# A change to a kernel

A Trainium2 kernel in Tile. Each change is traced through the code before it is run; then its result is given, and at the end why.

## The reference

~~~python
import math
import jax, jax.numpy as jnp
from jax import lax
import numpy as np
D_MODEL = 1024
BATCH = 1
SEQ = 512
DEPTH = 2
DEC_BATCH = 1
DEC_SEQ = 1024
PAST_LEN = 128
N_HEADS = 8
N_KV_HEADS = 2
HEAD_DIM = 64
ATT_WIDTH = N_HEADS * HEAD_DIM
KV_WIDTH = N_KV_HEADS * HEAD_DIM
WINDOW = 128
BLOCK = 128
ROPE_DIM = HEAD_DIM // 4
ROPE_THETA = 500000.0
F_GROUPS = 4
F_GROUP_DIM = 128
F_WIDTH = F_GROUPS * F_GROUP_DIM
PLE_DIM = 256
EPS = 1e-6
SPLITS = [ATT_WIDTH, KV_WIDTH, KV_WIDTH, ATT_WIDTH, F_WIDTH, F_WIDTH, D_MODEL, D_MODEL]
IN_WIDTH = sum(SPLITS)
SPLIT_IDX = list(np.cumsum(SPLITS)[:-1])
kernel_name = "hybrid_window_gqa_fnet_gated_encoder"
def rmsnorm(x, g):
    xf = x.astype(jnp.float32)
    y = xf * lax.rsqrt(jnp.mean(xf * xf, axis=-1, keepdims=True) + EPS)
    return (y * g.astype(jnp.float32)).astype(x.dtype)
def partial_rope(x, pos):
    half = ROPE_DIM // 2
    inv_freq = ROPE_THETA ** (-jnp.arange(0, ROPE_DIM, 2, dtype=jnp.float32) / ROPE_DIM)
    ang = pos.astype(jnp.float32)[:, None] * inv_freq[None, :]
    cos = jnp.cos(ang)[None, :, None, :].astype(x.dtype)
    sin = jnp.sin(ang)[None, :, None, :].astype(x.dtype)
    x1 = x[..., :half]
    x2 = x[..., half:ROPE_DIM]
    return jnp.concatenate([x1 * cos - x2 * sin, x2 * cos + x1 * sin, x[..., ROPE_DIM:]], axis=-1)
def band_attention(q, k, v, sink):
    B, S = q.shape[0], q.shape[1]
    nb = S // BLOCK
    R = N_HEADS // N_KV_HEADS
    qb = q.reshape(B, nb, BLOCK, N_KV_HEADS, R, HEAD_DIM)
    pad = ((0, 0), (BLOCK, BLOCK), (0, 0), (0, 0))
    kp = jnp.pad(k, pad).reshape(B, nb + 2, BLOCK, N_KV_HEADS, HEAD_DIM)
    vp = jnp.pad(v, pad).reshape(B, nb + 2, BLOCK, N_KV_HEADS, HEAD_DIM)
    kw = jnp.concatenate([kp[:, :-2], kp[:, 1:-1], kp[:, 2:]], axis=2)
    vw = jnp.concatenate([vp[:, :-2], vp[:, 1:-1], vp[:, 2:]], axis=2)
    s = jnp.einsum('bnqgrd,bnkgd->bngrqk', qb, kw).astype(jnp.float32) * (1.0 / math.sqrt(HEAD_DIM))
    qi = jnp.arange(BLOCK)[:, None]
    ki = jnp.arange(3 * BLOCK)[None, :]
    rel = ki - BLOCK - qi
    jpos = jnp.arange(nb)[:, None, None] * BLOCK + (ki - BLOCK)[None]
    valid = (jnp.abs(rel)[None] <= WINDOW) & (jpos >= 0) & (jpos < S)
    s = jnp.where(valid[None, :, None, None], s, -1e30)
    sk = sink.astype(jnp.float32).reshape(N_KV_HEADS, R)[None, None, :, :, None, None]
    m = jnp.maximum(jnp.max(s, axis=-1, keepdims=True), sk)
    e = jnp.exp(s - m)
    pr = (e / (jnp.sum(e, axis=-1, keepdims=True) + jnp.exp(sk - m))).astype(v.dtype)
    o = jnp.einsum('bngrqk,bnkgd->bnqgrd', pr, vw)
    return o.reshape(B, S, ATT_WIDTH)
def fourier_mix(u, w_fmix):
    B, S = u.shape[0], u.shape[1]
    ug = u.reshape(B, S, F_GROUPS, F_GROUP_DIM).astype(jnp.float32)
    f = jnp.real(jnp.fft.fft2(ug, axes=(1, 3), norm='ortho')).astype(u.dtype)
    y = jnp.einsum('bsgc,gcd->bsgd', f, w_fmix)
    return y.reshape(B, S, F_WIDTH)
def trunk(x, p, ln1, w_in, sink, w_fmix, w_ao, w_fo, w_out, w_pe, ln_pg, w_pg, ln_f):
    B, S, _ = x.shape
    pos = jnp.arange(S)
    h = x
    for i in range(DEPTH):
        hn = rmsnorm(h, ln1[i])
        z = hn @ w_in[i]
        q, k, v, ga, uf, gf, mga, mgf = jnp.split(z, SPLIT_IDX, axis=-1)
        q = partial_rope(q.reshape(B, S, N_HEADS, HEAD_DIM), pos)
        k = partial_rope(k.reshape(B, S, N_KV_HEADS, HEAD_DIM), pos)
        v = v.reshape(B, S, N_KV_HEADS, HEAD_DIM)
        a = band_attention(q, k, v, sink[i]) * jax.nn.silu(ga)
        f = fourier_mix(uf, w_fmix[i]) * jax.nn.silu(gf)
        merged = jax.nn.sigmoid(mga) * (a @ w_ao[i]) + jax.nn.sigmoid(mgf) * (f @ w_fo[i])
        h = h + merged @ w_out[i]
        gate = jax.nn.sigmoid(rmsnorm(h, ln_pg[i]) @ w_pg[i])
        h = h + (p[i].astype(h.dtype) @ w_pe[i]) * gate
    return rmsnorm(h, ln_f)
def setup_inputs(seed: int = 0) -> dict:
    key = jax.random.key(seed)
    ks = jax.random.split(key, 16)
    f32 = jnp.float32
    nrm = lambda k, shape, scale: jax.random.normal(k, shape, f32) * scale
    return {
        "x_prompt": nrm(ks[0], (BATCH, SEQ, D_MODEL), 1.0),
        "x_sample": nrm(ks[1], (DEC_BATCH, DEC_SEQ, D_MODEL), 1.0),
        "p_prompt": nrm(ks[2], (DEPTH, BATCH, SEQ, PLE_DIM), 1.0),
        "p_sample": nrm(ks[3], (DEPTH, DEC_BATCH, DEC_SEQ, PLE_DIM), 1.0),
        "ln1": 1.0 + nrm(ks[4], (DEPTH, D_MODEL), 0.01),
        "w_in": nrm(ks[5], (DEPTH, D_MODEL, IN_WIDTH), D_MODEL ** -0.5),
        "sink": nrm(ks[6], (DEPTH, N_HEADS), 0.5),
        "w_fmix": nrm(ks[7], (DEPTH, F_GROUPS, F_GROUP_DIM, F_GROUP_DIM), F_GROUP_DIM ** -0.5),
        "w_ao": nrm(ks[8], (DEPTH, ATT_WIDTH, D_MODEL), ATT_WIDTH ** -0.5),
        "w_fo": nrm(ks[9], (DEPTH, F_WIDTH, D_MODEL), F_WIDTH ** -0.5),
        "w_out": nrm(ks[10], (DEPTH, D_MODEL, D_MODEL), 0.5 * D_MODEL ** -0.5),
        "w_pe": nrm(ks[11], (DEPTH, PLE_DIM, D_MODEL), 0.5 * PLE_DIM ** -0.5),
        "ln_pg": 1.0 + nrm(ks[12], (DEPTH, D_MODEL), 0.01),
        "w_pg": nrm(ks[13], (DEPTH, D_MODEL, D_MODEL), D_MODEL ** -0.5),
        "ln_f": 1.0 + nrm(ks[14], (D_MODEL,), 0.01),
    }
def reference(x_prompt, x_sample, p_prompt, p_sample, ln1, w_in, sink, w_fmix, w_ao, w_fo,
              w_out, w_pe, ln_pg, w_pg, ln_f):
    y_prompt = trunk(x_prompt, p_prompt, ln1, w_in, sink, w_fmix, w_ao, w_fo, w_out, w_pe, ln_pg, w_pg, ln_f)
    y_sample = trunk(x_sample, p_sample, ln1, w_in, sink, w_fmix, w_ao, w_fo, w_out, w_pe, ln_pg, w_pg, ln_f)
    return (y_prompt, y_sample)
_drawn_inputs = setup_inputs
def setup_inputs(seed=0):
    import zlib
    import numpy as np
    out = dict(_drawn_inputs(seed))
    spreads = {}
    factors = {'ln1': 8.0, 'sink': 8.0, 'ln_pg': 8.0, 'ln_f': 5.745}
    for name, (base, spread) in spreads.items():
        noise = np.random.default_rng([zlib.crc32(name.encode()), seed]).standard_normal(out[name].shape)
        drawn = base * np.exp(spread * noise) if base else spread * noise
        out[name] = __import__('jax').numpy.asarray(drawn.astype(out[name].dtype))
    for name, factor in factors.items():
        out[name] = (out[name] * factor).astype(out[name].dtype)
    return out
~~~

## The kernel

This version passes the check below. Parts that the changes do not touch are left out, as marked.

~~~python
import math
from contextlib import ExitStack
import numpy as np
import concourse.bass as bass
import concourse.tile as tile
from concourse import mybir
from concourse._compat import with_exitstack
F32 = mybir.dt.float32
F32R = mybir.dt.float32r
I32 = mybir.dt.int32
AF = mybir.ActivationFunctionType
ALU = mybir.AluOpType
PSUM = bass.MemoryType.PSUM
DRAM = bass.MemoryType.DRAM
P = 128
D = 1024
KD = D // P
DEPTH = 2
T = 512
SEQS = ((0, 512, (0,)), (1, 1024, (1, 2)))
CHUNK_SEQ = (0, 1, 1)
CHUNK_POS = (0, 0, 512)
NCH = 3
EPS = 1e-6
# ... lines 25 to 33 stand in the diff
    nc = tc.nc
    V, S, G, PE, SY = nc.vector, nc.scalar, nc.gpsimd, nc.tensor, nc.sync
    cpool = ctx.enter_context(tc.tile_pool(name="const", bufs=1))
    sb = ctx.enter_context(tc.tile_pool(name="sb", bufs=1))
    ps = ctx.enter_context(tc.tile_pool(name="ps", bufs=1, space=PSUM))
    dr = ctx.enter_context(tc.tile_pool(name="dr", bufs=1, space=DRAM))
    count, turn = [0], [0]
# ... lines 41 to 43 left out
    def sbt(shape, dt, tag, bufs=None):
        return sb.tile(shape, dt, tag=tag, name=nm(tag), bufs=bufs or BUFS[tag])
    def scr():
        return sbt([P, T], F32, "scr")
    def big(shape, dt=F32):
# ... lines 49 to 57 stand in the diff
        return t.bitcast(F32)
    def hi_lo(hi, lo, src, lo_eng):
        S.copy(hi, src)
        lo_eng.tensor_tensor(lo, src, f(hi), op=ALU.subtract)
    def halves(src, lo_eng):
        t = big([P, 2, T], F32R)
        hi_lo(t[:, 0, :], t[:, 1, :], src, lo_eng)
        return t
    def mm3_steps(out, ws, xs, each):
        n = len(ws)
        for i, ((wh, wl), (xh, xl)) in enumerate(zip(ws, xs)):
            PE.matmul(out, wh, xh, start=i == 0, stop=False)
            PE.matmul(out, wh, xl, start=False, stop=False)
            PE.matmul(out, wl, xh, start=False, stop=i == n - 1)
            if (i + 1) % each == 0 and i + 1 < n:
                yield
    def mm3(out, ws, xs):
        for _ in mm3_steps(out, ws, xs, len(ws)):
            pass
# ... lines 77 to 87 left out
    dftc_sb = cpool.tile([P, 2, 2, P], F32R, tag="dftc_sb", name="dftc_sb")
    alt_sb = cpool.tile([P, 2], F32R, tag="alt_sb", name="alt_sb")
    def late_constants():
        SY.dma_start(mask_sb, mask)
        SY.dma_start(sink_sb, sink.partition_broadcast(P))
        V.tensor_scalar_mul(nsink_sb, sink_sb, -1.0)
        raw = big([P, 2, P])
        SY.dma_start(raw, dftc)
        hi_lo(dftc_sb[:, :, 0, :], dftc_sb[:, :, 1, :], raw, V)
        raw = big([P, 2])
        SY.dma_start(raw, alt)
        V.tensor_copy(alt_sb, raw)
    H = [dram([KD, P, T], f"h{c}") for c in range(NCH)]
    Q = [dram([P, 8, T], f"q{c}") for c in range(NCH)]
    K = [dram([P, 2, 2, s[1]], f"k{s[0]}") for s in SEQS]
    VV = [dram([s[1] // P, P, 2 * P], f"v{s[0]}") for s in SEQS]
    U = [dram([4, P, s[1]], f"u{s[0]}") for s in SEQS]
# ... lines 105 to 157 stand in the diff
                    if k == 1:
                        yield
            yield from product(0, a, "B11", True)
            s1 = scr()
            S.copy(s1, a)
# ... lines 163 to 178 left out
            yield from product(5, b, "T4", False)
            V.tensor_tensor(s1, b, s1, op=ALU.add)
            finish(1, 0, s1, True)
            yield
            yield from product(6, c, "B22", False)
# ... lines 184 to 190 stand in the diff
    def tick():
        due = [e for e in late if e[0] <= 1]
        late[:] = [e for e in late if e[0] > 1]
        for e in late:
            e[0] -= 1
        for _, fn in due:
            fn()
    def split(h, gain, k):
        t = big([P, 2, T], F32R)
        g = ln_sb[:, gain, k : k + 1]
        S.activation(t[:, 0, :], h, AF.Copy, scale=g)
        V.scalar_tensor_tensor(t[:, 1, :], h, g, f(t[:, 0, :]), op0=ALU.mult, op1=ALU.subtract)
        return t[:, 0, :], t[:, 1, :]
    class Norm:
        def __init__(self):
            self.acc = None
        def add(self, h, eng=G):
            if self.acc is None:
                self.acc = scr()
                S.activation(self.acc, h, AF.Square)
            else:
                sq = scr()
                S.activation(sq, h, AF.Square)
                eng.tensor_tensor(self.acc, self.acc, sq, op=ALU.add)
        def stats(self):
            st = pst("misc")
            for j in range(4):
                PE.matmul(st[:, j : j + 1], self.acc[:, j * P : (j + 1) * P], mean_sb, start=True, stop=True)
            v, r, z = (sbt([P, 4], F32, "tiny") for _ in range(3))
            V.tensor_scalar(v, st[:, 0:4], EPS, None, op0=ALU.add)
            V.tensor_scalar(r.bitcast(I32), v.bitcast(I32), 1, None, op0=ALU.arith_shift_right)
            V.tensor_scalar(r.bitcast(I32), r.bitcast(I32), -1.0, float(0x5F3759DF), op0=ALU.mult, op1=ALU.add)
            for _ in range(3):
                V.scalar_tensor_tensor(z, r, -0.5, r, op0=ALU.mult, op1=ALU.mult)
                V.tensor_tensor(z, z, v, op=ALU.mult)
                V.scalar_tensor_tensor(r, z, 1.5, r, op0=ALU.add, op1=ALU.mult)
            self.r = r
        def scale(self):
            rb_ps, r = pst("misc"), self.r
            for j in range(4):
                PE.transpose(rb_ps[:, j * P : (j + 1) * P], r[:, j : j + 1].to_broadcast([P, P]), ident_sb)
            rb = scr()
            V.tensor_copy(rb, rb_ps)
            return rb
    def normed(h, k, gain, rb):
        V.scalar_tensor_tensor(h, h, ln_sb[:, gain, k : k + 1], rb, op0=ALU.mult, op1=ALU.mult)
    def two(t):
        return t[:, 0, :], t[:, 1, :]
    def pair_parts(x, b11, b12, b21, b22):
        t1, t2 = scr(), scr()
        x["B11"].append(two(halves(b11, V)))
        G.tensor_tensor(t1, b12, b11, op=ALU.subtract)
        G.tensor_tensor(t2, b22, t1, op=ALU.subtract)
        x["T2"].append(two(halves(t2, V)))
        x["T1"].append(two(halves(t1, V)))
        G.tensor_tensor(b12, b22, b12, op=ALU.subtract)
        x["T3"].append(two(halves(b12, V)))
        x["B21"].append(two(halves(b21, V)))
# ... lines 249 to 256 stand in the diff
                    normed(hs[j][i], k + 4 * j, gain, rbs[i])
            yield
            pair_parts(x, hs[0][0], hs[0][1], hs[1][0], hs[1][1])
            yield
# ... lines 261 to 274 stand in the diff
            s, pos = CHUNK_SEQ[c], CHUNK_POS[c]
            tp = pst("misc")
            for j in range(4):
                PE.transpose(tp[:, j * P : (j + 1) * P], a[:, j * P : (j + 1) * P], ident_sb)
            t = big([P, 4, 4, 64], F32R)
# ... lines 280 to 284 left out
        def finish(self, m, c, out, in_sbuf):
            s, pos = CHUNK_SEQ[c], CHUNK_POS[c]
            def copied():
                if in_sbuf:
                    return out
                a = scr()
# ... lines 291 to 297 stand in the diff
            elif m == MT_V:
# ... lines 299 to 308 stand in the diff
                b = scr()
                S.activation(b, out, AF.Tanh, scale=0.5)
                V.scalar_tensor_tensor(b, b, 1.0, out, op0=ALU.add, op1=ALU.mult)
                SY.dma_start(GU[c][m - MT_GA if m < MT_U else 4 + m - MT_GF], b)
            else:
# ... lines 314 to 408 stand in the diff
            pl, a = scr(), scr()
            SY.dma_start(pl, PL[c][m])
            V.tensor_tensor(a, out, rb[c], op=ALU.mult)
            S.activation(a, a, AF.Tanh, scale=0.5)
# ... lines 413 to 422 stand in the diff
                if m % 3 == 2:
                    S.activation(h, h, AF.Copy, scale=g)
                    G.tensor_tensor(o, h, r, op=ALU.mult)
# ... lines 426 to 473 stand in the diff
            SY.dma_start(raw, p[l, c].rearrange("k p t -> p k t"))
            return raw
        ws, raws = {}, []
        for k in range(2):
            raws.append(big([P, 2, T]))
            SY.dma_start(raws[-1], w_pe[l, k].rearrange("p (i d) -> p i d", i=2))
        raw = load(0)
# ... lines 481 to 486 left out
        for c in range(NCH):
            ts = [halves(raw[:, k, :], V) for k in range(2)]
            parts = [(t[:, 0, :], t[:, 1, :]) for t in ts]
            yield
            for m in range(KD):
                if m == 4 and c + 1 < NCH:
                    raw = load(c + 1)
                o = slice(m % 4 * P, m % 4 * P + P)
                out = pst("mm")
                mm3(out, [(ws[k, m // 4][:, 0, o], ws[k, m // 4][:, 1, o]) for k in range(2)], parts)
                a = scr()
                S.copy(a, out)
                SY.dma_start(PL[c][m], a)
                yield
# ... lines 501 to 506 stand in the diff
        def load(u):
            c, b, kv = units[u]
            s, (qb, k0, k1) = CHUNK_SEQ[c], window(c, b)
            if kv == 0:
                blocks[c, b] = {}
# ... lines 512 to 520 left out
        def scores(u):
            c, b, kv = units[u]
# ... lines 523 to 528 left out
            for i in range(4):
                head = 4 * kv + i
                sc = pst("sc")
# ... lines 532 to 535 left out
                pr, e = t[:, i % 2, :], slice(i, i + 1)
# ... lines 537 to 541 left out
                S.activation(pr, pr, AF.Exp, bias=nmx[:, e], scale=0.125, accum_out=rs[:, e])
                if i % 2:
                    yield
            V.tensor_tensor(es, sink_sb[:, l, 4 * kv : 4 * kv + 4], nmx, op=ALU.add)
            S.activation(es, es, AF.Exp)
# ... lines 547 to 564 stand in the diff
                    tp = pst("misc")
                    for i in range(4):
                        PE.transpose(tp[:, i * P : (i + 1) * P], probs[i][:, kt * P : (kt + 1) * P], ident_sb)
                    ts.append(halves(tp, V))
                    yield
                if kt:
                    for j in range(2):
                        PE.matmul(o, vw[:, kt - 1, kv * P : (kv + 1) * P], ts[kt - 1][:, j, :],
# ... lines 573 to 587 stand in the diff
        yield
        if slim:
            for u in range(len(units)):
                yield from scores(u)
# ... lines 592 to 605 left out
    def fourier(l, s):
        n_tok, chunks = SEQS[s][1], SEQS[s][2]
        half, quart = n_tok // 2, n_tok // 4
        n = n_tok // 512
        norm, tabs = 1.0 / math.sqrt(n_tok * P), (tab0, tab1)
        def load(g):
            u = big([P, n_tok])
            SY.dma_start(u, U[s][g])
            return u
        def fold(u):
            uf = big([P, 2, half])
# ... lines 617 to 620 left out
            us = []
            for i in range(2):
                t = big([P, 2, half], F32R)
                hi_lo(t[:, 0, :], t[:, 1, :], uf[:, i, :], V)
                us.append((t[:, 0, :], t[:, 1, :]))
            um = sbt([P, 2, 2], F32R, "tiny")
# ... lines 627 to 655 stand in the diff
            us, um = folded
            if g < 3:
                u = load(g + 1)
            ab = []
# ... lines 660 to 666 stand in the diff
                        PE.matmul(pm[:, j : j + 2 * P], uh, cw[i][:, :, gs], start=True, stop=False)
                        PE.matmul(pm[:, j : j + P], ul, cw[i][:, 0, gs], start=False, stop=True)
                    pv = pm[:, : 2 * n * P].rearrange("p (t h d) -> p t h d", t=n, h=2)
                    av = a[:, par * n * P : (par + 1) * n * P].rearrange("p (t d) -> p t d", t=n)
                    S.copy(av, pv[:, :, 1])
                    V.tensor_tensor(av, av, pv[:, :, 0], op=ALU.add)
                yield
                t = big([P, 2, 2 * n * P], F32R)
# ... lines 675 to 681 stand in the diff
            V.tensor_scalar_mul(am[:, 1:2], pm[:, 0:1], -norm)
            yield
            gus = []
            for c in chunks:
                gus.append(scr())
                SY.dma_start(gus[-1], GU[c][4 + g])
# ... lines 688 to 694 stand in the diff
                mm3(acc[i][:, :quart], wx, [(tab[i][:, 0, t, :], tab[i][:, 1, t, :]) for t in range(n)])
                if i == 0:
                    for t in range(n):
                        for j in range(2):
                            PE.matmul(acc[0][:, quart : quart + 2], wx[t][j], alt_sb,
# ... lines 700 to 728 left out
    def chain(*gens):
        for g in gens:
            yield from g
    def run(main, others):
        n, due = 0, 0.0
        aux, start, rate = others.pop(0) if others else (iter(()), 0, 0.0)
        for _ in main:
            n += 1
            if others and n == others[0][1]:
                for _ in aux:
                    pass
                aux, start, rate = others.pop(0)
            if n >= start:
                due += rate
                while due >= 1.0:
                    due -= 1.0
# ... lines 745 to 808 stand in the diff
    mask[:, 2] = np.where(i[None, :] <= i[:, None], 0.0, -1e30)
    def cs(a, n, scale):
        a = a % n
        w = 2.0 * np.pi * a / n
        c = np.where((4 * a) % n == 0, np.round(np.cos(w)), np.cos(w))
# ... lines 814 to 816 left out
    def table(n_tok):
        n, quart = n_tok // 512, n_tok // 4
        out = np.zeros((P, 4, n, quart), np.float64)
        scale = 1.0 / math.sqrt(n_tok * P)
        for par in range(2):
# ... lines 822 to 827 left out
    return dict(
        rope=rope.astype(f32), ident=np.eye(P, dtype=f32), mask=mask.reshape(P, 3 * P), dftc=dftc,
        tab0=table(512), tab1=table(1024), alt=alt.astype(f32),
    )
def _columns():
    heads = [h for i in range(4) for h in (i, 4 + i)]
# ... lines 834 to 840 stand in the diff
def kernel(**inputs):
    import concourse.bacc as bacc
    from concourse.bass_utils import run_bass_kernel_spmd
    a = {k: np.asarray(v) for k, v in inputs.items()}
    cols, perm = _columns()
    def chunks(prompt, sample):
# ... lines 847 to 849 left out
    def tiles(w):
        d, k, m = w.shape
        return np.ascontiguousarray(w.reshape(d, k // P, P, m // P, P).transpose(0, 3, 2, 1, 4))
    arrays = dict(
        x=chunks(a["x_prompt"][0], a["x_sample"][0]),
        p=chunks(a["p_prompt"][:, 0], a["p_sample"][:, 0]),
        w_in=tiles(a["w_in"][:, :, cols]),
        w_af=tiles(np.concatenate([a["w_ao"][:, perm], a["w_fo"]], axis=1)),
        w_out=tiles(a["w_out"]), w_pe=a["w_pe"].reshape(DEPTH, 2, P, D), w_pg=tiles(a["w_pg"]),
        w_fm=np.ascontiguousarray(a["w_fmix"].transpose(0, 2, 1, 3)),
# ... lines 860 to 875 left out
~~~

## The check

Each version is built for the chip and then run in the instruction-level simulator with its race detector on. The run must end, and the outputs must be finite and agree with the reference within bounds. A version can fail by a data race, a semaphore race, a deadlock, NaN or inf, wrong values, a read of memory that it has not written, or a refusal by the build. The simulator fills memory that was never written with NaN and refuses most reads of bytes that still belong to an earlier tile. Tile gives a tile its slot at its first write; tiles of one tag take their slots in the order in which the code first writes them, while other ready work may be reordered; a deadlock over slots is found when the kernel is built.

## Change 1, to the kernel above

~~~diff
--- before.py
+++ after.py
@@ -25,9 +25,8 @@
 MT_K, MT_V, MT_Q, MT_GA, MT_U, MT_GF, MT_G = 0, 1, 2, 6, 10, 14, 18
 NMT = 34
 PAIR = (1, 2)
-ORDER = (1, 2, 0)
 BUFS = dict(act=45, scr=16, tiny=12, stat=20)
-PS_BUFS = dict(mm=3, sc=2, o=2, misc=1)
+PS_BUFS = dict(mm=3, sc=2, o=1, misc=2)
 @with_exitstack
 def trunk(ctx: ExitStack, tc: tile.TileContext, x, p, w_in, w_af, w_out, w_pe, w_pg, w_fm,
           ln, sink, rope, ident, mask, dftc, tab0, tab1, alt, y):
@@ -49,9 +48,11 @@
         return sbt(shape, dt, "act")
     def pst(tag):
         return ps.tile([P, T], F32, tag=tag, name=nm(tag), bufs=PS_BUFS[tag])
+    def any_ps():
+        turn[0] += 1
+        return pst(("mm", "sc", "mm", "sc", "mm", "o")[turn[0] % 6])
     def mm_ps():
-        turn[0] += 1
-        return pst(("mm", "sc", "o", "mm", "sc", "o", "mm")[turn[0] % 7])
+        return pst("mm")
     def dram(shape, name):
         return dr.tile(shape, F32, tag=name, name=name)
     def f(t):
@@ -105,53 +106,68 @@
     GU = [dram([8, P, T], f"gu{c}") for c in range(NCH)]
     GT = [dram([2 * KD, P, T], f"gt{c}") for c in range(NCH)]
     FX = [dram([P, 8, T], f"fx{c}") for c in range(NCH)]
+    CW = dram([P, 2, 2, 4 * P], "cw")
+    TAB = [dram([P, 4, 2, s[1] // 512, s[1] // 4], f"tab{s[0]}") for s in SEQS]
     PL = [dram([KD, P, T], f"pl{c}") for c in range(NCH)]
-    def load_w(src, pieces=((4, G), (4, G))):
-        raw = big([P, KD, P])
-        out, at = [None] * KD, 0
-        t = [big([P, 2, 4, P], F32R) for _ in range(2)]
-        for n, eng in pieces:
-            r, q = slice(at, at + n), slice(at % 4, at % 4 + n)
-            SY.dma_start(raw[:, r], src[:, r])
-            hi_lo(t[at // 4][:, 0, q], t[at // 4][:, 1, q], raw[:, r], eng)
-            at += n
-        return [(t[k // 4][:, 0, k % 4, :], t[k // 4][:, 1, k % 4, :]) for k in range(KD)]
+    class Weights:
+        def __init__(self, sources, engs):
+            self.sources, self.engs, self.raw, self.w, self.at = sources, engs, {}, {}, 0
+        def load(self, i):
+            if i < len(self.sources):
+                self.raw[i] = big([P, KD, P])
+                for r in (slice(0, 4), slice(4, 8)):
+                    SY.dma_start(self.raw[i][:, r], self.sources[i][:, r])
+        def split(self, i):
+            if i < len(self.sources):
+                self.w[i] = []
+                for r, eng in zip((slice(0, 4), slice(4, 8)), self.engs):
+                    t = big([P, 2, 4, P], F32R)
+                    hi_lo(t[:, 0], t[:, 1], self.raw[i][:, r], eng)
+                    self.w[i] += [(t[:, 0, k, :], t[:, 1, k, :]) for k in range(4)]
+        def start(self):
+            self.load(0)
+            self.load(1)
+            self.split(0)
+        def get(self):
+            i = self.at
+            self.at += 1
+            self.load(i + 2)
+            self.split(i + 1)
+            return self.w.pop(i)
     class Pair:
         ORDER = ("A11", "S2", "S1", "S3", "A12", "A22", "S4")
-        LEAD = 2
-        def __init__(self, src0, src1):
-            r0, r1 = big([P, KD, P]), big([P, KD, P])
-            SY.dma_start(r0, src0)
-            SY.dma_start(r1, src1)
-            self.a = dict(A11=r0[:, :4], A12=r0[:, 4:], A21=r1[:, :4], A22=r1[:, 4:])
-            self.w = {}
-        def prepare(self, i):
-            a, name = self.a, self.ORDER[i]
-            if name == "S2":
-                a["S1"], a["S2"] = sbt([P, 4, P], F32, "scr"), sbt([P, 4, P], F32, "scr")
-                G.tensor_tensor(a["S1"], a["A21"], a["A22"], op=ALU.add)
-                G.tensor_tensor(a["S2"], a["S1"], a["A11"], op=ALU.subtract)
-            elif name == "S3":
-                a["S3"] = sbt([P, 4, P], F32, "scr")
-                G.tensor_tensor(a["S3"], a["A11"], a["A21"], op=ALU.subtract)
-            elif name == "S4":
-                a["S4"] = a["S2"]
-                G.tensor_tensor(a["S4"], a["A12"], a["S2"], op=ALU.subtract)
-            t = big([P, 2, 4, P], F32R)
-            hi_lo(t[:, 0], t[:, 1], a[name], V if i % 2 else G)
-            self.w[name] = [(t[:, 0, k, :], t[:, 1, k, :]) for k in range(4)]
-        def steps(self, x, finish, following):
+        def __init__(self, sources):
+            self.sources, self.a, self.w = sources, {}, {}
+        def load(self, p):
+            if 2 * p < len(self.sources):
+                r0, r1 = big([P, KD, P]), big([P, KD, P])
+                SY.dma_start(r0, self.sources[2 * p])
+                SY.dma_start(r1, self.sources[2 * p + 1])
+                self.a[p] = dict(A11=r0[:, :4], A12=r0[:, 4:], A21=r1[:, :4], A22=r1[:, 4:])
+        def prepare(self, n):
+            for b in range(len(self.w), min(n + 1, 7 * (len(self.sources) // 2))):
+                p, i = divmod(b, 7)
+                a, name = self.a[p], self.ORDER[i]
+                if name == "S2":
+                    a["S1"], a["S2"] = sbt([P, 4, P], F32, "scr"), sbt([P, 4, P], F32, "scr")
+                    G.tensor_tensor(a["S1"], a["A21"], a["A22"], op=ALU.add)
+                    G.tensor_tensor(a["S2"], a["S1"], a["A11"], op=ALU.subtract)
+                elif name == "S3":
+                    a["S3"] = sbt([P, 4, P], F32, "scr")
+                    G.tensor_tensor(a["S3"], a["A11"], a["A21"], op=ALU.subtract)
+                elif name == "S4":
+                    a["S4"] = a["S2"]
+                    G.tensor_tensor(a["S4"], a["A12"], a["S2"], op=ALU.subtract)
+                t = big([P, 2, 4, P], F32R)
+                hi_lo(t[:, 0], t[:, 1], a[name], V if i % 2 else G)
+                self.w[b] = [(t[:, 0, k, :], t[:, 1, k, :]) for k in range(4)]
+        def steps(self, p, x, finish, lead):
             a, b, c = pst("mm"), pst("mm"), pst("mm")
-            nxt = None
             def product(i, bank, xs, first):
-                nonlocal nxt
-                if i == 3 and following is not None:
-                    nxt = following()
-                if i + self.LEAD < 7:
-                    self.prepare(i + self.LEAD)
-                elif nxt is not None:
-                    nxt.prepare(i + self.LEAD - 7)
-                for k, ((wh, wl), (xh, xl)) in enumerate(zip(self.w[self.ORDER[i]], x[xs])):
+                if i == 2:
+                    self.load(p + 1)
+                self.prepare(7 * p + i + lead)
+                for k, ((wh, wl), (xh, xl)) in enumerate(zip(self.w[7 * p + i], x[xs])):
                     for n, (w, v) in enumerate(((wh, xh), (wh, xl), (wl, xh))):
                         PE.matmul(bank, w, v, start=first and k == 0 and n == 0, stop=k == 3 and n == 2,
                                   skip_group_check=True)
@@ -184,7 +200,6 @@
             V.tensor_tensor(q, c, q, op=ALU.add)
             finish(0, 1, q, True)
             yield
-            return nxt
     late = []
     def after(n, fn):
         late.append([n, fn])
@@ -249,8 +264,8 @@
         G.tensor_tensor(b21, b21, t2, op=ALU.subtract)
         x["T4"].append(two(halves(b21, V)))
         x["B22"].append(two(halves(b22, V)))
-    def pair_normed(x, gain, rbs, tile):
-        for k in range(4):
+    def pair_normed(x, gain, rbs, tile, rows):
+        for k in rows:
             hs = [[tile(i, kk) for i in range(2)] for kk in (k, k + 4)]
             for j in range(2):
                 for i in range(2):
@@ -261,14 +276,16 @@
     class Projection:
         def __init__(self, l, chunks):
             self.rope = {}
-            for c in chunks:
-                self.rope[c] = big([P, 2, T])
-                SY.dma_start(self.rope[c], rope[:, :, CHUNK_POS[c] : CHUNK_POS[c] + T].rearrange("i p t -> p i t"))
-        def roped(self, out, c):
+            for i in range(2):
+                for c in chunks:
+                    self.rope[c, i] = big([P, 2, T])
+                    at = slice(CHUNK_POS[c], CHUNK_POS[c] + T)
+                    SY.dma_start(self.rope[c, i], rope[i, :, :, at].rearrange("i p t -> p i t"))
+        def roped(self, out, c, i):
             a, b = scr(), scr()
-            V.tensor_tensor(a, out, self.rope[c][:, 0, :], op=ALU.mult)
-            V.stream_shuffle(b, out, [i + 8 if i < 8 else i - 8 if i < 16 else i for i in range(32)])
-            G.tensor_tensor(b, b, self.rope[c][:, 1, :], op=ALU.mult)
+            V.tensor_tensor(a, out, self.rope[c, i][:, 0, :], op=ALU.mult)
+            V.stream_shuffle(b, out, [j ^ 8 if i else j ^ 1 for j in range(32)])
+            G.tensor_tensor(b, b, self.rope[c, i][:, 1, :], op=ALU.mult)
             V.tensor_tensor(a, a, b, op=ALU.add)
             return halves(a, V)
         def transposed(self, a, c):
@@ -291,7 +308,7 @@
                 S.copy(a, out)
                 return a
             if m == MT_K:
-                t = self.roped(out, c)
+                t = self.roped(out, c, 0)
                 for r in (0, 64):
                     for kv in range(2):
                         SY.dma_start(K[s][r : r + 64, kv, :, pos : pos + T], f(t)[64 * kv : 64 * kv + 64])
@@ -299,10 +316,10 @@
                 a = copied()
                 after(1, lambda: self.transposed(a, c))
             elif m < MT_GA:
-                t = self.roped(out, c)
-                to = Q[c].rearrange("(a d) h t -> d a h t", a=2)
-                for kv in range(2):
-                    SY.dma_start(to[:, :, 4 * kv + m - MT_Q, :], f(t)[64 * kv : 64 * kv + 64])
+                t = self.roped(out, c, 1) if m == MT_Q else halves(out, V)
+                for i in range(2):
+                    r = 64 * i + 16 * (m - MT_Q)
+                    SY.dma_start(Q[c][r : r + 16].rearrange("d h t -> (d h) t"), f(t)[:, i, :])
             elif MT_U <= m < MT_GF:
                 SY.dma_start(U[s][m - MT_U, :, pos : pos + T], copied())
             elif m < MT_G:
@@ -314,95 +331,90 @@
                 a = out if in_sbuf else scr()
                 S.activation(a, out, AF.Tanh, scale=0.5)
                 SY.dma_start(GT[c][m - MT_G], a)
-    def project_prompt(l, source, rb):
-        us = []
+    def first_prompt(parts):
+        us, n = [], Norm()
         for k in range(0, KD, 2):
             us.append(big([P, 2, T]))
-            for i in range(2):
-                SY.dma_start(us[-1][:, i, :], source[k + i])
-        if rb is None:
-            n = Norm()
-            for k in range(KD):
-                n.add(us[k // 2][:, k % 2, :], V)
-            n.stats()
-            yield
-            rb = n.scale()
-        parts = []
+            SY.dma_start(us[-1], x[0, k : k + 2].rearrange("k p t -> p k t"))
+        yield
         for k in range(KD):
-            h = us[k // 2][:, k % 2, :]
+            n.add(us[k // 2][:, k % 2, :], V)
+            yield
+        n.stats()
+        yield
+        yield from prompt_normed(parts, 0, n, us)
+    def prompt_normed(parts, l, n, hs):
+        rb = n.scale()
+        yield
+        for k in range(KD):
+            h = hs[k // 2][:, k % 2, :]
             normed(h, k, l, rb)
             parts.append(two(halves(h, V)))
-        w = load_w(w_in[l, 0])
+            yield
+    def project_prompt(l, parts, ws):
         p = Projection(l, (0,))
-        yield "made"
         for m in range(NMT):
-            following = load_w(w_in[l, m + 1]) if m + 1 < NMT else load_w(w_af[l, 0])
-            out = pst("mm")
+            w, out = ws.get(), mm_ps()
             yield from mm3_steps(out, w, parts, 2)
             tick()
             p.finish(m, 0, out, False)
             yield
-            w = following
-        handed.append(w)
-    def project_pair(l, x, w):
+    def project_pair(l, x, ws):
         p = Projection(l, PAIR)
         for m in range(0, NMT, 2):
-            steps = w.steps(x, lambda i, j, out, sb: p.finish(m + i, PAIR[j], out, sb),
-                            (lambda: Pair(w_in[l, m + 2], w_in[l, m + 3])) if m + 2 < NMT else None)
-            while True:
-                try:
-                    next(steps)
-                except StopIteration as e:
-                    w = e.value
-                    break
+            for _ in ws.steps(m // 2, x, lambda i, j, out, sb: p.finish(m + i, PAIR[j], out, sb),
+                              4 if m < MT_GA else 2):
                 tick()
                 yield
-    def merge(l, w):
+    def mixed(c, tiles, parts):
+        for k in tiles:
+            t = scr()
+            SY.dma_start(t, FX[c][:, k, :])
+            yield
+            parts[c].append(two(halves(t, V)))
+    def merge(l, chunks, parts, ws, bank, groups):
         last = l == DEPTH - 1
-        raws, first = early.pop(), early.pop()
-        parts = {1: first}
-        merged = [[] for _ in range(NCH)]
+        merged = {c: [] for c in chunks}
+        outs = {c: [] for c in chunks}
         for m in range(KD):
-            following = load_w(w_af[l, m + 1] if m + 1 < KD else w_out[l, 0])
-            for c in ORDER:
+            w = ws.get()
+            for c in chunks:
                 ga, gf = scr(), scr()
-                if m == 0 and c != 0:
-                    parts[ORDER[c]] = split_mixed(raws)
-                    if c == 1:
-                        raws = load_mixed(0)
                 SY.dma_start(ga, GT[c][2 * m])
                 SY.dma_start(gf, GT[c][2 * m + 1])
-                ao, fo = mm_ps(), mm_ps()
+                ao, fo = bank(), bank()
                 mm3(ao, w[:4], parts[c][:4])
+                yield
                 mm3(fo, w[4:], parts[c][4:])
                 V.scalar_tensor_tensor(ga, ga, 1.0, ao, op0=ALU.add, op1=ALU.mult)
                 V.scalar_tensor_tensor(gf, gf, 1.0, fo, op0=ALU.add, op1=ALU.mult)
-                if m % 2 == 0:
-                    merged[c].append(big([P, 2, T]))
-                G.tensor_tensor(merged[c][-1][:, m % 2, :], ga, gf, op=ALU.add)
-            w = following
-        parts = {}
-        for c in ORDER:
-            ts = [halves(merged[c][k // 2][:, k % 2, :], V) for k in range(KD)]
-            parts[c] = [(t[:, 0, :], t[:, 1, :]) for t in ts]
-        hs, norm, rb = [[] for _ in range(NCH)], [Norm() for _ in range(NCH)], [None] * NCH
+                if len(chunks) == 1:
+                    G.tensor_tensor(gf, ga, gf, op=ALU.add)
+                    outs[c].append(two(halves(gf, V)))
+                else:
+                    if m % 2 == 0:
+                        merged[c].append(big([P, 2, T]))
+                    G.tensor_tensor(merged[c][-1][:, m % 2, :], ga, gf, op=ALU.add)
+                yield
+        if len(chunks) > 1:
+            for c in chunks:
+                outs[c] = [two(halves(merged[c][k // 2][:, k % 2, :], V)) for k in range(KD)]
+        hs, norm, rb = {c: [] for c in chunks}, {c: Norm() for c in chunks}, {}
         for m in range(KD):
-            following = load_w(w_out[l, m + 1] if m + 1 < KD else w_pg[l, 0])
-            for c in ORDER:
-                out = mm_ps()
-                mm3(out, w, parts[c])
+            w = ws.get()
+            for c in chunks:
+                out = bank()
                 old = scr()
                 SY.dma_start(old, x[c, m] if l == 0 else H[c][m])
+                yield from mm3_steps(out, w, outs[c], 4)
                 if m % 2 == 0:
                     hs[c].append(big([P, 2, T]))
                 h = hs[c][-1][:, m % 2, :]
                 V.scalar_tensor_tensor(h, out, 0.25, old, op0=ALU.mult, op1=ALU.add)
                 norm[c].add(h)
-            w = following
-        parts = [None] * NCH
-        for c in ORDER:
-            parts[c] = [split(hs[c][k // 2][:, k % 2, :], 2 + l, k) for k in range(KD)]
-        norm2, norm = norm, [Norm() for _ in range(NCH)]
+                yield
+        parts = {c: [split(hs[c][k // 2][:, k % 2, :], 2 + l, k) for k in range(KD)] for c in chunks}
+        norm2, norm = norm, {c: Norm() for c in chunks}
         def finish(m, c, out):
             if m == 0:
                 rb[c] = norm2[c].scale()
@@ -413,10 +425,11 @@
             V.scalar_tensor_tensor(a, a, 1.0, pl, op0=ALU.add, op1=ALU.mult)
             h = hs[c][m // 2][:, m % 2, :]
             V.scalar_tensor_tensor(h, a, 0.5, h, op0=ALU.mult, op1=ALU.add)
-            norm[c].add(h, V if (m > 3 if last and c == 0 else m == KD - 1) else G)
+            norm[c].add(h, V if m > 3 else G)
             if not last:
                 SY.dma_start(H[c][m], h)
         def result(c):
+            norm[c].stats()
             r = norm[c].scale()
             for m in range(KD):
                 o, h, g = scr(), hs[c][m // 2][:, m % 2, :], ln_sb[:, 4, m : m + 1]
@@ -426,48 +439,23 @@
                 else:
                     V.scalar_tensor_tensor(o, h, g, r, op0=ALU.mult, op1=ALU.mult)
                 SY.dma_start(y[c, m], o)
-        groups = ((1, 2), (0,)) if last else (ORDER,)
-        for n, group in enumerate(groups):
+        for group in groups:
             for m in range(KD):
-                if m + 1 < KD or n + 1 < len(groups):
-                    alone = last and (m == KD - 1 or n == 1)
-                    following = load_w(w_pg[l, (m + 1) % KD], ((4, G), (4, V)) if alone else ((4, G), (4, G)))
-                else:
-                    following = None
+                w = ws.get()
                 for c in group:
-                    out = mm_ps()
-                    mm3(out, w, parts[c])
+                    out = bank()
+                    yield from mm3_steps(out, w, parts[c], 4)
                     tick()
                     if m == 0:
                         norm2[c].stats()
                         after(min(2, len(group)), lambda c=c, out=out: finish(0, c, out))
                     else:
                         finish(m, c, out)
-                w = following
-            if not last:
-                pass
-            elif n == 0:
+                    yield
+            if last:
                 for c in group:
-                    norm[c].stats()
                     result(c)
-            else:
-                norm[0].stats()
-                result(0)
-        return hs, norm
-    def load_mixed(c):
-        ts = [big([P, 2, T]) for _ in range(4)]
-        for k, t in enumerate(ts):
-            SY.dma_start(t, FX[c][:, 2 * k : 2 * k + 2, :])
-        return ts
-    def split_mixed(raws):
-        ts = [halves(raws[k // 2][:, k % 2, :], V) for k in range(8)]
-        return [(t[:, 0, :], t[:, 1, :]) for t in ts]
-    def start_merge():
-        raws = load_mixed(1)
-        for _ in range(4):
-            yield
-        early.append(split_mixed(raws))
-        early.append(load_mixed(2))
+        done.append((hs, norm))
     def embed(l):
         def load(c):
             raw = big([P, 2, T])
@@ -501,6 +489,7 @@
     def attention(l, chunks, slim):
         units = [(c, b, kv) for c in chunks for b in range(4) for kv in range(2)]
         blocks = {}
+        lo, up = slice(0, 64), slice(64, 128)
         def window(c, b):
             qb, n_blocks = CHUNK_POS[c] // P + b, SEQS[CHUNK_SEQ[c]][1] // P
             return qb, max(qb - 1, 0), min(qb + 2, n_blocks)
@@ -547,18 +536,19 @@
             V.tensor_tensor(rd, rs, es, op=ALU.add)
             V.reciprocal(rd, rd)
             for i, pr in enumerate(probs):
-                V.tensor_scalar_mul(pr, pr, rd[:, i : i + 1])
+                S.activation(pr, pr, AF.Copy, scale=rd[:, i : i + 1])
             blocks[c, b][kv]["probs"] = probs
         def values(u):
             c, b, kv = units[u]
             _, k0, k1 = window(c, b)
             nk, vw, probs = k1 - k0, blocks[c, b]["vw"], blocks[c, b][kv]["probs"]
             o = pst("o")
-            blocks[c, b][kv]["o"] = o
-            if kv == 1:
-                gate = scr()
+            if kv == 0:
+                gate, a2 = scr(), scr()
                 SY.dma_start(gate.rearrange("p (i t) -> p i t", i=4),
                              GU[c][0:4, :, b * P : (b + 1) * P].rearrange("i p t -> p i t"))
+                blocks[c, b].update(gate=gate, a2=a2)
+            gate, a2 = blocks[c, b]["gate"], blocks[c, b]["a2"]
             ts = []
             for kt in range(nk + 1):
                 if kt < nk:
@@ -573,15 +563,11 @@
                                   start=kt == 1 and j == 0, stop=kt == nk and j == 1)
                     yield
             yield
+            a, (main, rest) = scr(), ((lo, up), (up, lo))[kv]
+            S.copy(a[main, :], o[rest, :])
+            V.tensor_tensor(a2[main, :], o[main, :], a[main, :], op=ALU.add)
             if kv == 1:
                 yield
-                o = [blocks[c, b][i]["o"] for i in range(2)]
-                a, a2 = scr(), scr()
-                lo, up = slice(0, 64), slice(64, 128)
-                S.copy(a[lo, :], o[0][up, :])
-                S.copy(a[up, :], o[1][lo, :])
-                V.tensor_tensor(a2[lo, :], o[0][lo, :], a[lo, :], op=ALU.add)
-                V.tensor_tensor(a2[up, :], o[1][up, :], a[up, :], op=ALU.add)
                 G.tensor_tensor(a2, a2, gate, op=ALU.mult)
                 SY.dma_start(FX[c][:, 0:4, b * P : (b + 1) * P], a2.rearrange("p (i t) -> p i t", i=4))
         load(0)
@@ -627,29 +613,41 @@
             S.copy(um[:, 0, :], u[:, half : half + 2])
             V.tensor_tensor(um[:, 1, :], u[:, half : half + 2], f(um[:, 0, :]), op=ALU.subtract)
             return us, um
-        wraw = big([P, 4 * P])
-        SY.dma_start(wraw.rearrange("p (g d) -> p g d", g=4), w_fm[l])
+        cw = [big([P, 2, 4 * P], F32R) for _ in range(2)]
+        if s == 0:
+            wraw = big([P, 4 * P])
+            SY.dma_start(wraw.rearrange("p (g d) -> p g d", g=4), w_fm[l])
+        else:
+            for i in range(2):
+                SY.dma_start(f(cw[i]), CW[:, i])
         u = load(0)
-        raws = [big([P, 2, n, quart]) for _ in range(2)]
-        for i, raw in enumerate(raws):
-            SY.dma_start(raw, tabs[s][:, 2 * i : 2 * i + 2])
-        yield
-        yield
-        wt = halves(wraw, V)
+        if s == 0:
+            t = big([P, 4, 2, n, quart], F32R)
+            tab = [t[:, i] for i in range(4)]
+        else:
+            tab = [big([P, 2, n, quart], F32R) for _ in range(4)]
+        if l == 0:
+            raws = [big([P, 2, n, quart]) for _ in range(2)]
+            for i, raw in enumerate(raws):
+                SY.dma_start(raw, tabs[s][:, 2 * i : 2 * i + 2])
+        else:
+            for i in range(4):
+                SY.dma_start(f(tab[i]), TAB[s][:, i])
+        yield
+        yield
         folded = fold(u)
-        yield
-        cw = []
-        for i in range(2):
-            pm = pst("misc")
-            mm3(pm, [(dftc_sb[:, i, 0, :], dftc_sb[:, i, 1, :])], [(wt[:, 0, :], wt[:, 1, :])])
-            cw.append(halves(pm, V))
-            yield
-        tab = []
-        for raw in raws:
+        if s == 0:
+            wt = halves(wraw, V)
             for i in range(2):
-                t = big([P, 2, n, quart], F32R)
-                hi_lo(t[:, 0], t[:, 1], raw[:, i], G)
-                tab.append(t)
+                pm = pst("misc")
+                mm3(pm, [(dftc_sb[:, i, 0, :], dftc_sb[:, i, 1, :])], [(wt[:, 0, :], wt[:, 1, :])])
+                hi_lo(cw[i][:, 0, :], cw[i][:, 1, :], pm, V)
+                SY.dma_start(CW[:, i], f(cw[i]))
+                yield
+        if l == 0:
+            for i in range(4):
+                hi_lo(tab[i][:, 0], tab[i][:, 1], raws[i // 2][:, i % 2], G)
+                SY.dma_start(TAB[s][:, i], f(tab[i]))
         yield
         for g in range(4):
             gs = slice(g * P, (g + 1) * P)
@@ -660,7 +658,7 @@
             for i in range(2):
                 a = scr()[:, : 2 * n * P]
                 for par in range(2):
-                    pm = pst("misc")
+                    pm = pst(("misc", "o", "misc")[(2 * i + par) % 3])
                     for t in range(n):
                         j, lo = 2 * t * P, 2 * t * P + par
                         uh, ul = (z[:, lo : lo + 2 * P - 1 : 2] for z in us[i])
@@ -675,7 +673,7 @@
                 hi_lo(t[:, 0, :], t[:, 1, :], a, V)
                 ab.append(t)
                 yield
-            pm = pst("misc")
+            pm = pst("o")
             mm3(pm[:, 0:2], [(cw[0][:, 0, gs], cw[0][:, 1, gs])], [(um[:, 0, :], um[:, 1, :])])
             am = sbt([P, 2], F32, "tiny")
             V.tensor_scalar_mul(am[:, 0:1], pm[:, 0:1], norm)
@@ -688,7 +686,7 @@
             if g < 3:
                 folded = fold(u)
             yield
-            acc = [pst("sc"), pst("sc"), pst("o"), pst("o")]
+            acc = [pst("sc"), pst("sc"), pst("misc"), pst("misc")]
             for i in range(4):
                 a, par = ab[i // 2], i % 2
                 wx = [(a[:, 0, (par * n + t) * P :][:, :P], a[:, 1, (par * n + t) * P :][:, :P]) for t in range(n)]
@@ -745,64 +743,91 @@
                     next(aux, None)
         for _ in aux:
             pass
-    early, handed = [], []
-    def first_pair(into):
+    done = []
+    def first_pair(xs):
         us, ns = {}, [Norm(), Norm()]
+        for k in range(0, KD, 2):
+            for i, c in enumerate(PAIR):
+                u = big([P, 2, T])
+                SY.dma_start(u, x[c, k : k + 2].rearrange("k p t -> p k t"))
+                us[i, k], us[i, k + 1] = u[:, 0, :], u[:, 1, :]
+        yield
         for k in range(KD):
-            u = big([P, 2, T])
-            for i, c in enumerate(PAIR):
-                SY.dma_start(u[:, i, :], x[c, k])
-                us[i, k] = u[:, i, :]
             for i in range(2):
-                ns[i].add(us[i, k], V if k % 2 else G)
-            if k % 2:
-                yield
+                ns[i].add(us[i, k], V if (k + i) % 2 else G)
+            yield
+        yield from pair_scaled(xs, 0, ns, lambda i, k: us[i, k])
+    def pair_scaled(xs, l, ns, tile):
         for n in ns:
             n.stats()
         yield
-        rbs = [n.scale() for n in ns]
-        yield
-        late_constants()
-        yield from pair_normed(into, 0, rbs, lambda i, k: us[i, k])
-    def next_pair(into, l, hs, norm):
-        ns = [norm[c] for c in PAIR]
-        for n in ns:
-            n.stats()
-        yield
-        rbs = [n.scale() for n in ns]
-        yield
-        yield from pair_normed(into, l, rbs, lambda i, k: hs[PAIR[i]][k // 2][:, k % 2, :])
+        rbs.extend(n.scale() for n in ns)
+        yield
+        tiles.append(tile)
+    def pair_made(xs, l):
+        yield from pair_normed(xs, l, rbs, tiles[-1], range(3))
+    def streams(l):
+        last = l == DEPTH - 1
+        tail = [w_af[l, m] for m in range(KD)] + [w_out[l, m] for m in range(KD)]
+        gate = [w_pg[l, m] for m in range(KD)]
+        return tail + gate + tail + (gate + gate if last else gate)
+    def w_ins(l):
+        return [w_in[l, m] for m in range(NMT)]
     SY.dma_start(ident_sb, ident)
-    hs, norm, rb = None, None, None
+    parts, tiles, rbs = [], [], []
+    first = first_prompt(parts)
+    run(embed(0), [(first, 1, 0.7)])
+    late_constants()
+    ws = Weights(w_ins(0), (G, V))
+    ws.start()
     for l in range(DEPTH):
-        xs = empty = {n: [] for n in ("B11", "T2", "T1", "T3", "B21", "T4", "B22")}
-        w = None
-        run(embed(l), [(first_pair(xs) if l == 0 else next_pair(xs, l, hs, norm), 2 if l == 0 else 1, 1.0 if l else 0.7)])
-        if l:
+        last = l == DEPTH - 1
+        xs = {n: [] for n in ("B11", "T2", "T1", "T3", "B21", "T4", "B22")}
+        rbs.clear()
+        if l == 0:
+            make = first_pair(xs)
+        else:
+            make = pair_scaled(xs, l, [norm[c] for c in PAIR], lambda i, k: hs[PAIR[i]][k // 2][:, k % 2, :])
+        run(project_prompt(l, parts, ws), [
+            (make, 2, 0.35),
+            (chain(attention(l, (0,), False), fourier(l, 0), pair_made(xs, l)), 4 * MT_U - 12, 1.7),
+        ])
+        for _ in pair_normed(xs, l, rbs, tiles[-1], range(3, 4)):
+            pass
+        pairs = Pair(w_ins(l))
+        pairs.load(0)
+        pairs.prepare(3)
+        ws = Weights(streams(l) + ([] if last else w_ins(l + 1)), (G, G))
+        fx = {c: [] for c in range(NCH)}
+        run(project_pair(l, xs, pairs), [
+            (attention(l, PAIR, True), 14 * 5, 1.4),
+        ])
+        ws.start()
+        for _ in mixed(0, range(8), fx):
+            pass
+        run(merge(l, (0,), fx, ws, mm_ps, ((0,),)), [
+            (chain(fourier(l, 1), mixed(1, range(8), fx), mixed(2, range(8), fx)), 1, 1.4),
+        ])
+        hs, norm = done.pop()
+        parts = []
+        aux = []
+        if not last:
             norm[0].stats()
-            rb = norm[0].scale()
-        w = Pair(w_in[l, 0], w_in[l, 1])
-        for i in range(Pair.LEAD):
-            w.prepare(i)
-        run(project_pair(l, xs, w), [(attention(l, PAIR, True), 14 * 5, 1.33)])
-        prompt = project_prompt(l, x[0] if l == 0 else H[0], rb)
-        while next(prompt) != "made":
-            pass
-        run(prompt, [
-            (fourier(l, 1), 2, 1.7),
-            (chain(attention(l, (0,), False), start_merge(), fourier(l, 0)), 4 * MT_U, 1.8),
-        ])
-        hs, norm = merge(l, handed.pop())
+            aux = [(prompt_normed(parts, l + 1, norm[0], hs[0]), 2 * 2 * KD, 0.4)]
+            run(embed(l + 1), [])
+        run(merge(l, PAIR, fx, ws, any_ps, ((1,), (2,)) if last else (PAIR,)), aux)
+        hs, norm = done.pop()
 def _constants():
     f32 = np.float32
     inv = (f32(500000.0) ** (-np.arange(0, 16, 2, dtype=f32) / f32(16))).astype(f32)
     ang = np.arange(1024, dtype=f32)[:, None] * inv[None, :]
     cos, sin = np.cos(ang.astype(np.float64)).T, np.sin(ang.astype(np.float64)).T
-    rope = np.zeros((2, P, 1024), np.float64)
-    rope[0] = 1.0
-    for r in (0, 64):
-        rope[0, r : r + 8], rope[0, r + 8 : r + 16] = cos, cos
-        rope[1, r : r + 8], rope[1, r + 8 : r + 16] = -sin, sin
+    rope = np.zeros((2, 2, P, 1024), np.float64)
+    rope[:, 0] = 1.0
+    for r in range(16):
+        sign = 1.0 if r % 2 else -1.0
+        for rows, j in (((r, 64 + r), 0), (slice(8 * r, 8 * r + 8), 1)):
+            rope[j, 0, rows], rope[j, 1, rows] = cos[r // 2], sign * sin[r // 2]
     i = np.arange(P)
     mask = np.zeros((P, 3, P), f32)
     mask[:, 0] = np.where(i[None, :] >= i[:, None], 0.0, -1e30)
@@ -834,7 +859,10 @@
     perm = np.concatenate([np.arange(h * 64, h * 64 + 64) for h in heads])
     q, k, v, ga, uf, gf, mga, mgf = (int(z) for z in np.cumsum([0, 512, 128, 128, 512, 512, 512, 1024]))
     r = np.arange
-    cols = [k + r(128), v + r(128), q + perm, ga + perm, uf + r(512), gf + r(512)]
+    order = np.concatenate([np.arange(16).reshape(2, 8).T.ravel(), np.arange(16, 64)])
+    k_cols = np.concatenate([k + order, k + 64 + order])
+    q_cols = q + (order[:, None] + 64 * r(8)[None, :]).ravel()
+    cols = [k_cols, v + r(128), q_cols, ga + perm, uf + r(512), gf + r(512)]
     for m in range(8):
         cols += [mga + m * 128 + r(128), mgf + m * 128 + r(128)]
     return np.concatenate(cols), perm
~~~

### Trace

1. Hunks in order.
 - `PS_BUFS`: `o` 2 to 1, `misc` 1 to 2. `ORDER` is removed.
 - `mm_ps` uses `mm` only; `any_ps` rotates mm/sc/o.
 - New DRAM tiles `CW`, `TAB`. `load_w` becomes `Weights`; `Pair` numbers its blocks across pairs.
 - `pair_normed` takes rows. `Projection` holds two rope tiles per chunk, with new shuffles and a new Q store.
 - `project_prompt` takes finished parts. `merge` becomes a generator over chosen chunks.
 - `attention`: scaling on ScalarE; `gate` and `a2` are made at kv 0.
 - `fourier`: cached tables; `acc` uses sc and misc.
 - The driver runs prompt before pair, merges twice, and moves `embed(l + 1)`.
 - The rope table and the column order change.

2. PSUM count: 3+2+1+2 = 8 banks of [128, 512] fp32, 2 KiB each. This is the whole 16 KiB per partition and no more.

3. Does `any_ps` starve? In `merge(l, PAIR, ...)`, `ao, fo = bank(), bank()` takes neighbours in mm, sc, mm, sc, mm, o. The m = 0 gate outputs wait two ticks: c=1 appends 2, c=2's tick makes it 1, and the tick at m=1, c=1 runs it. At most three outputs are open, on mm/sc/o in rotation, and each tag has enough slots. For one-chunk groups `after(min(2, len(group)))` gives 1, so `finish(0)` runs before `finish(1)` and `rb[c]` is set in time.

4. Can `acc = [pst("sc"), pst("sc"), pst("misc"), pst("misc")]` block the main stream's misc users? The main stream's `stats` and `scale` tiles wait only until `acc` is drained, and the printed `acc` matmuls need nothing from that chunk's norm. No cycle shows.

5. Rope. Head order is 0, 8, 1, 9, ..., so rows r = 2j and 2j+1 hold x1[j] and x2[j]. For K, `j ^ 1` swaps them; sign -1 on even rows and +1 on odd gives x1 cos - x2 sin and x2 cos + x1 sin. For Q, `q_cols` orders by dimension then head, so tile MT_Q has row 8r + head; `j ^ 8` swaps r and r^1, inside 32 lanes. The table rows `slice(8 * r, 8 * r + 8)` match. The 16 rotated dims fill exactly the first Q tile, so `halves(out, V)` suffices for the others. `Q[c][r : r + 16]` flattened as (d h) has 128 rows, and `Q[c]` has 64 rows each for hi and lo. K and Q use one dimension order, so the scores agree.

6. `Weights`: start loads 0 and 1 and splits 0. `get` number 0 loads 2, splits 1, returns 0. At the last index both guards stop. Stream order on a non-last layer: tail (16), gate (8), tail (16), gate (8), then w_in of the next layer. `merge(0)` takes 8+8+8, the pair merge the same, and the next prompt starts at w_in 0. On the last layer the pair merge takes two gate rounds, which `gate + gate` supplies.

7. act slots, 45. In the early pair projection: xs 28, weights 5, two raw sets 4, rope 4, so 41, leaving 4 for finish tiles. For pair merge: fx 16, weights about 6, merged 8, prompt hs 4, so 34. The tiles of attention stand partly in left-out lines, so no full total can be formed. New big tiles such as [P,4,2,1,128] and [P,2,2,256] are at most 4 KiB per partition.

8. The gate now loads at kv 0. When are `GU[0][0:4]` written? m = 6..9. Each m yields 3+1 = 4 times, so `GU[0][3]` is emitted by n = 40. The attention stream starts at `4 * MT_U - 12` = 28, right after m = 6. From 28 to 39 about 20 auxiliary steps run. The printed `scores` yields twice per unit, so a values call soon after `scores(0)` would read gate rows 2 and 3 ahead of their store in code order. How the non-slim loop orders scores and values, and whether the omitted lines yield, is left out, so this stays a strong suspicion and not a proof.

9. `o` with one slot: at kv 0 `S.copy(a[main, :], o[rest, :])` and the add into `a2[main, :]` drain `o` before the next unit. The add has a single PSUM input and an SBUF one, which is legal. Rows `main` = lo then up fill all of `a2`.

10. `CW` is written by `fourier(l, 0)` and read by `fourier(l, 1)` afterwards in code order. `TAB` is written in layer 0 and read in layer 1. `um` and `folded` come before their uses.

11. `PL`, whose producers moved. `PL = [dram([KD, P, T], f"pl{c}") ...]` has one copy per chunk and no layer index. `embed(l)` stores `SY.dma_start(PL[c][m], a)` for all three chunks. The reader is `SY.dma_start(pl, PL[c][m])` in merge's `finish`. Layer 0 by hand: `embed(0)` fills PL[0..2]; `run(merge(0, (0,), ...))` reads PL[0], correct. Then `if not last:` executes `run(embed(l + 1), [])` to exhaustion, storing p[1] @ w_pe[1] into PL[0], PL[1] and PL[2]. Only after that comes `run(merge(l, PAIR, ...), aux)`, whose finish reads PL[1] and PL[2].

12. Does anything save the layer 0 values of chunks 1 and 2? The read is issued inside finish, in code after the whole embed, and no earlier load of `PL[1]` or `PL[2]` exists. Tile orders read after write faithfully, so the newer values arrive. Before the change `embed(l)` ran at the top of layer l, ahead of that layer's merge. Now the sample trunk adds (p[1] @ w_pe[1]) * gate in layer 0, an independent draw. w_pe has scale 0.5 * 256^-0.5, so each entry is about 0.5 in deviation, and the gate about half on average: an error of a few tenths on h. It is finite and far beyond rounding.

13. Weighing. The overwritten `PL` follows from printed lines alone and holds on every schedule: finite but wrong `y_sample`. The early gate load would show sooner, as unwritten DRAM, if the omitted loop calls `values(0)` within 20 steps; that rests on unseen lines. The forecast is that the outputs will disagree with the reference because layer 0's sample merge uses layer 1's embedding.

Verdict before the run: it gives wrong values (chance of passing: 4 in 100).

### Result

The version produced NaN or inf.

~~~text
NonfiniteError: gu0_88 has 49152 nan elements, 75%
~~~

## Trying a fix

Steps 8 and 11. The 49152 NaNs, at 75%, imply a read of 65536 elements, one `GU[0][0:4]` gate block: three of four rows unstored, as at the start on 28. A start at `4 * MT_U` follows all four stores; `PL` needs one copy per layer.

~~~diff
--- before.py
+++ after.py
@@ -109,5 +109,5 @@
     CW = dram([P, 2, 2, 4 * P], "cw")
     TAB = [dram([P, 4, 2, s[1] // 512, s[1] // 4], f"tab{s[0]}") for s in SEQS]
-    PL = [dram([KD, P, T], f"pl{c}") for c in range(NCH)]
+    PL = [[dram([KD, P, T], f"pl{i}x{c}") for c in range(NCH)] for i in range(DEPTH)]
     class Weights:
         def __init__(self, sources, engs):
@@ -420,5 +420,5 @@
                 rb[c] = norm2[c].scale()
             pl, a = scr(), scr()
-            SY.dma_start(pl, PL[c][m])
+            SY.dma_start(pl, PL[l][c][m])
             V.tensor_tensor(a, out, rb[c], op=ALU.mult)
             S.activation(a, a, AF.Tanh, scale=0.5)
@@ -485,5 +485,5 @@
                 a = scr()
                 S.copy(a, out)
-                SY.dma_start(PL[c][m], a)
+                SY.dma_start(PL[l][c][m], a)
                 yield
     def attention(l, chunks, slim):
@@ -791,5 +791,5 @@
         run(project_prompt(l, parts, ws), [
             (make, 2, 0.35),
-            (chain(attention(l, (0,), False), fourier(l, 0), pair_made(xs, l)), 4 * MT_U - 12, 1.7),
+            (chain(attention(l, (0,), False), fourier(l, 0), pair_made(xs, l)), 4 * MT_U, 1.7),
         ])
         for _ in pair_normed(xs, l, rbs, tiles[-1], range(3, 4)):
~~~

The store for m = 9 is emitted before yield 40, where attention now begins, so all four gate rows are written. Each merge reads its own layer's embedding. The copies cost only DRAM. The later start leaves about 96 main yields, and `run` drains any rest. The main risk is a slot deadlock over `act` or `scr`, since parts of attention are left out, or another fault hidden until now; it looks smaller than the chance of agreement. Chance of passing: 77 in 100.

The patched version passed the check.

The pass confirms that the start at `4 * MT_U` cures the unwritten read; it also moves the first scores, which read no gate, behind the four stores in code order. The version was not run on a chip. It gives up starting attention 12 main yields earlier and keeps the rest of the change. The per-layer `PL` tiles mend the second fault that the trace found, but no run tested that hunk alone.

## Why change 1 failed

The deciding rule comes from the code: generator order is program order, and Tile cannot make a read wait for a store traced later. Before the change the start at `4 * MT_U` put every gate load of the prompt after the four stores, and the load stood at kv 1.

The second fault has the mirror rule: a read gets the last store traced before it. `PL` was safe while `embed(l)` ran at the top of its own layer, before that layer's merge and after the previous one.

A chip would be harmed too (not run): leftover DRAM would serve as gates, and in layer 1 layer 0's gates.

The trace in hindsight. Step 8 had the place and the numbers, 28, 40 and about 20 steps, but stopped at "a strong suspicion and not a proof" because the loop was left out. It also named rows 2 and 3; the missing ones were 1, 2 and 3, so the load fell before the store of m = 7. The printed yields go further: one opening yield plus two for each of eight units is 17, so even all scores first puts the gate load near step 18 of 20, unless unseen lines yield more.

Step 13 then ranked the certain value error first, although it conceded the gate load "would show sooner", and here the unwritten DRAM read as NaN, which ended the run.

Steps 11 and 12 hold as read from the printed lines.

To carry over. When a change moves the start count or the rate of an interleaved generator, or moves a load earlier in it, count the producer's yields up to the last DRAM tile that the load covers, and compare with the earliest step that can issue the load. Rank an unwritten read ahead of a wrong value found only at the output.
